# A change to a kernel

A Trainium2 kernel in raw Bass. Each change is traced through the code before it is run; then its result is given, and at the end why.

## The inputs

From the reference program:

~~~python
D_MODEL = 1024
BATCH = 1
SEQ = 256
DEPTH = 2
CHUNK = 64
Q_BLOCK = 128
N_A_LAYERS = DEPTH // 2
N_B_LAYERS = DEPTH - N_A_LAYERS
SSM_GROUP = 16
SSM_GROUPS = D_MODEL // SSM_GROUP
SSM_STATE = 64
DT_MIN = 0.001
DT_MAX = 0.1
N_HEADS = 16
QK_NOPE_DIM = 64
QK_ROPE_DIM = 32
V_HEAD_DIM = 64
Q_LORA_RANK = 256
KV_LORA_RANK = 256
ROPE_THETA = 10000.0
ATTN_SCALE = 1.0 / math.sqrt(QK_NOPE_DIM + QK_ROPE_DIM)
D_FF = ((8 * D_MODEL + 3 * 256 - 1) // (3 * 256)) * 256
EPS = 1e-6
HEAD_DIM = 64
MEM_LEN = 256
MEM_HEADS = 4
MEM_W = MEM_HEADS * HEAD_DIM
MIX_W = D_MODEL
BR_W = MIX_W - MEM_W
A_HEADS = BR_W // HEAD_DIM
B_HEADS = BR_W // (2 * HEAD_DIM)
LORA_W = 64
LORA_A = 64
N_A = DEPTH // 2
N_B = DEPTH - N_A
A_SHIFT = 3 * BR_W + LORA_W + LORA_A
A_IN = A_SHIFT + BR_W + 2 * MEM_W
B_IN = 2 * BR_W + 2 * MEM_W
NORM_EPS = 1e-6
LNX_EPS = 64e-5
_drawn_inputs = setup_inputs
def setup_inputs(seed=0):
    out = dict(first_inputs(seed))
    for name, value in second_inputs(seed + 1).items():
        if name != "x":
            out[name + "_2"] = value
    return out
def setup_inputs(seed=0):
    import zlib
    import numpy as np
    out = dict(_drawn_inputs(seed))
    spreads = {}
    factors = {'norm1_g': 7.839,
     'norm2_g': 2.709,
     's5_lam_re': 200.0,
     's5_b_glu': 8.0,
     'kv_ada_b': 3.423,
     'kv_norm_g': 8.0,
     'kv_a_norm_g': 8.0,
     'k_nope_norm_g': 8.0,
     'k_rope_norm_g': 8.0,
     'mla_q_norm_g': 8.0,
     'mla_q_nope_norm_g': 8.0,
     'mla_q_rope_norm_g': 8.0,
     'mem_norm_2': 8.0,
     'a_lnx_b_2': 22.008,
     'b_lam_k1_2': 25.53,
     'post_norm_2': 2.799,
     'a_w2_2': 8.0,
     'a_a0_2': 8.0,
     'a_a2_2': 3.308,
     'a_k_k_2': 8.0,
     'a_k_a_2': 8.0,
     'a_r_k_2': 2.908,
     'a_lnx_w_2': 8.0,
     'kv_norm_2': 8.0,
     'b_lam_q2_2': 2.921,
     'b_lam_k2_2': 32.109,
     'b_subln_2': 22.161}
    for name, (base, spread) in spreads.items():
        noise = np.random.default_rng([zlib.crc32(name.encode()), seed]).standard_normal(out[name].shape)
        drawn = base * np.exp(spread * noise) if base else spread * noise
        out[name] = __import__('jax').numpy.asarray(drawn.astype(out[name].dtype))
    for name, factor in factors.items():
        out[name] = (out[name] * factor).astype(out[name].dtype)
    return out
~~~

## The kernel

This version passes the check below. Parts that the changes do not touch are left out, as marked.

~~~python
from contextlib import ExitStack
import math
import numpy as np
import concourse.bass as bass
from concourse import mybir
F32 = mybir.dt.float32
I32 = mybir.dt.int32
ALU = mybir.AluOpType
ACT = mybir.ActivationFunctionType
AX_X = mybir.AxisListType.X
P = 128
T = 256
D = 1024
KC = D // P
# ... lines 15 to 25 left out
RKV = RQ = 256
# ... lines 27 to 30 left out
MW = 256
BR = 768
# ... lines 33 to 35 left out
B_IN = 2 * BR + 2 * MW
# ... lines 37 to 44 left out
RING = 4
PANEL = 2048
ARING = 2
# ... lines 48 to 58 left out
MEMORY_STEPS = [("scores", 0), ("scores", 1), ("turn", 0), ("scores", 2), ("values", 0), ("turn", 1),
# ... lines 60 to 68 left out
def shape_constants():
    p = np.arange(P)
    parts = {}
# ... lines 72 to 100 left out
    for l in range(6):
        b = 1 << l
        hi, lo = t[None, :], row[:, None]
# ... lines 104 to 114 left out
    at, cols = {}, 0
    for n, a in parts.items():
        at[n] = (cols, a.shape[1])
        cols += a.shape[1]
    return at, np.concatenate([np.asarray(a, np.float32) for a in parts.values()], axis=1)
# ... lines 120 to 134 left out
    at, counts = {}, []
# ... lines 136 to 142 left out
def blocks_kernel(nc, a, constants, out):
    ctx = ExitStack()
    with ctx:
# ... lines 146 to 160 left out
        arena = sb("arena", ARENA)
# ... lines 162 to 165 left out
        def done(name):
            if name not in sems:
                sems[name] = ctx.enter_context(nc.semaphore(name))
            return sems[name]
# ... lines 170 to 183 left out
            def step(self):
                self.n += 1
                self.last = (done(self.name), self.n)
                return done(self.name), 1
            def signals(self, name):
                made[name] = made.get(name, 0) + 1
                self.last = (done(name), made[name])
                return done(name), 1
            def empties(self, key):
                b, n = use[key]
                self.last = (emptied[b], n)
                return emptied[b], 1
        def next_bank(key, pool="a"):
            b = POOLS[pool][turns[pool] % len(POOLS[pool])]
            turns[pool] += 1
            n = bank_uses[b]
            bank_uses[b] += 1
            use[key] = (b, n + 1)
            return emptied[b], n
        def fills(key):
            return filled[use[key][0]], 1
        def filled_at(key):
            b, n = use[key]
            return filled[b], n
        def emptied_at(key):
            b, n = use[key]
            return emptied[b], n
        def bank_of(key):
            return psum[:, use[key][0], :]
# ... lines 213 to 239 left out
        hT3 = hT[:, :].rearrange("p (k t) -> p k t", t=T)
# ... lines 241 to 299 left out
        def ada_slot(i):
            if i < WIDE:
                return ADA_SLOTS[i], ADA_SLOTS[:i + 1].count(ADA_SLOTS[i])
            slot = i % ARING
            earlier = ADA_SLOTS.count(slot)
            return slot, earlier + (i - WIDE) // ARING + 1
        def ada_here(i):
            slot, turn_ = ada_slot(i)
# ... lines 308 to 381 left out
        q_mem = e2(2 * T).rearrange("p (m t) -> p m t", t=T)
# ... lines 383 to 391 left out
        NB = NBR * T
# ... lines 393 to 424 left out
        kT, qT = [tokens(f2(NB)) for _ in range(2)]
        v_sh = f2(2 * BR).rearrange("p (b n) -> p b n", n=BR)
        h_kv = f2(KC * T).rearrange("p (k t) -> p k t", t=T)
        post_gain = f2(D)
        row_sq = f2(D)
        sub_root, sub_rstd = [stat[:, i * 2 * HB:(i + 1) * 2 * HB] for i in range(2)]
        row_ss = f2(2 * 4).rearrange("p (b i) -> p b i", b=2)
        row_rms = f2(3 * 2).rearrange("p (m b) -> p m b", m=3)
        o_sq = tokens(f2(NB))
        mixT = [hT3, f2(KC * T).rearrange("p (k t) -> p k t", t=T)]
# ... lines 435 to 440 stand in the diff
        MIXED = KC - NBR // 2
        ND = 2 * HB
        GATE_PANELS = [3, 4, 5, 7]
        PIECES = [(i, m) for i in GATE_PANELS for m in range(2 * KC)]
        PLAN, at = [], 0
        for what, steps, counts in (("diff", ND + LAG + 1, [2]), ("memory", len(MEMORY_STEPS), [3, 3, 3, 3, 4])):
            for u in range(steps):
                n = counts[u % len(counts)]
                PLAN.append((what, u, PIECES[at:at + n]))
# ... lines 450 to 453 left out
        class MemoryPairs:
# ... lines 455 to 459 left out
            def query(self, p, r):
                return q_mem[r * HD:(r + 1) * HD, p // 2, p % 2 * P:(p % 2 + 1) * P]
# ... lines 462 to 466 left out
            def dst(self, p):
                return mixT[self.l][:, NBR + p // 2, p % 2 * P:(p % 2 + 1) * P]
        memory = MemoryPairs
        UPDATES = [None, ("dn", 0), ("wo1",), ("dn", 1)]
        HEAD_LAG = 2
        head_p = pslots.rearrange("p i t -> p (i t)").rearrange("p (i t) -> p i t", t=3 * P)
        head_t = tslots.rearrange("p i t -> p (i t)").rearrange("p (i t) -> p i t", t=3 * P)
        taken = [0]
        weights = []
        def in_columns(name, w, n_cols, order=None):
# ... lines 477 to 482 stand in the diff
        UNITS = NDN - 1 + DOWN_PANELS * KC // 2
        gate_up_at, down_at = {}, {}
        def down_pairs(q):
            return range(4 * q, min(4 * q + 4, NDN))
        def swiglu_halves(l):
            wg, wu = [a[x][l].rearrange("(k p) n -> p k n", p=P) for x in ("ffn_w_gate", "ffn_w_up")]
            wd = a["ffn_w_down"][l].rearrange("(k p) n -> p k n", p=P)
            for j in range(NDN):
                gate_up_at[l, j] = len(weights)
                for w in (wg, wu):
                    weights.append((w[:, :, j * 256:(j + 1) * 256], (KC, 256), ("p7", l, j) if j else ("gu", l, 1)))
            for i in range(KC // 2):
                for q in range(DOWN_PANELS):
                    ks = [2 * x for x in down_pairs(q)]
                    down_at[l, DOWN_PANELS * i + q] = len(weights)
                    weights.append((wd[:, ks[0]:ks[-1] + 2, i * 256:(i + 1) * 256], (2 * len(ks), 256),
                                    ("half", l, DOWN_PANELS * i + q)))
        def swiglu_weights(l):
# ... lines 501 to 504 left out
            for j in range(NDN + 1):
                if j < NDN:
                    for w in (wg, wu):
                        weights.append((w[:, :, j * 256:(j + 1) * 256], (KC, 256), ("gu", l, 2 * j + 1)))
                if j:
                    weights.append((wd[j - 1], (2, D), ("down", l, j - 1) if j < NDN else ("dn", l, 3)))
# ... lines 511 to 538 left out
        order = list(range(2 * RING))
        uses = [[] for _ in places]
        place, turn, before = [], [], []
        for i, (_, _, key) in enumerate(weights):
# ... lines 543 to 550 left out
        def slot(i):
            shape = weights[i][1]
            return places[place[i]][:, 0:shape[0] * shape[1]].rearrange("p (k n) -> p k n", n=shape[1])
        def landed_at(i):
            return panel_landed[place[i]], 16 * turn[i]
# ... lines 556 to 585 left out
        def _(eng):
            pe = Program("tensor")
            def mm(dst, w, x, first=True, last=True):
                return eng.matmul(dst, w, x, start=first, stop=last)
            def panel():
                i = taken[0]
                taken[0] += 1
                return slot(i), (panel_landed[place[i]], 16 * turn[i])
# ... lines 594 to 632 left out
            def ada_panels(first, n):
                for i in range(first, first + n):
                    blk, ks = ADA_PANELS[i]
                    m = ada_width(blk)
                    slot, _ = ada_slot(i)
# ... lines 638 to 780 left out
            def own_inputs(kh, r):
                eng.wait_ge(*next_bank(("y5", kh, r), "b"))
                for x in range(4):
                    for k4 in range(4):
                        g = 32 * kh + 8 * k4 + 2 * x + r
                        eng.matmul(y5_at(kh, r, k4, x), U[:, g, :], toep4[:, :, g, :], start=x == 0, stop=False,
                                   skip_group_check=True)
# ... lines 788 to 850 left out
            def mean_of_sum(key, pool="a"):
                eng.wait_ge(*next_bank(key, pool))
                eng.wait_ge(done("square_sums"), SUMS.index(key) + 1)
# ... lines 854 to 863 left out
            def spread_rstd(key):
                eng.wait_ge(done("rstd_columns"), COLUMN_NORMS.index(key) + 1)
# ... lines 866 to 869 left out
            def project(name, x, n_cols, chunks=KC, ready=None, pool="a", order=None):
                order = order or range((n_cols + 255) // 256)
                for i in order:
                    m = min(256, n_cols - 256 * i)
                    w, landed = panel()
                    eng.wait_ge(*landed)
                    key = (*name, i) if isinstance(name, tuple) else (name, i)
                    eng.wait_ge(*next_bank(key, pool))
                    ps = bank_of(key).rearrange("p (m t) -> p m t", t=T)
                    for j in range(m // P):
                        for k in range(chunks):
                            if ready and i == order[0] and j == 0:
                                eng.wait_ge(done(ready[0]), ready[1] + k + 1)
                            last = mm(ps[:, j, :], w[:, k, j * P:(j + 1) * P], x[:, k, :], k == 0, k == chunks - 1)
                    last.then_inc(*fills(key))
# ... lines 885 to 908 left out
            def swiglu_of_halves(l, h_base):
                g, landed = panel()
                eng.wait_ge(*landed)
                u, landed = panel()
                eng.wait_ge(*landed)
                first_chunks(l, h_base, g, u)
                def multiply(key, w, x, first=True):
                    ps = bank_of(key)
                    for m in range(2):
                        for k in range(KC // 2):
                            last = eng.matmul(ps[:, m * P:(m + 1) * P], w[:, k, m * P:(m + 1) * P], x[:, k, :],
                                              start=first and m == 0 and k == 0, stop=k == KC // 2 - 1,
                                              skip_group_check=True)
                    return last
                lo, hi = slice(0, KC // 2), slice(KC // 2, KC)
                t1, t2, t3, t4 = [h_sums[:, x] for x in range(4)]
                for j in range(1, NDN):
                    g, landed = panel()
                    eng.wait_ge(*landed)
                    u, landed = panel()
                    eng.wait_ge(*landed)
                    n, nth, pool = unit_of(l, j), nth_of(l, j), "ab"[j % 2]
                    s1, s2, s4 = [unit_sums(j)[:, x] for x in range(3)]
# ... lines 932 to 953 left out
                for i in range(KC // 2):
# ... lines 955 to 957 left out
                    px, py = [bank_of(x).rearrange("p (x t) -> p x t", t=P) for x in (dp, dn)]
                    for q in range(DOWN_PANELS):
                        js = down_pairs(q)
                        d = DOWN_PANELS * i + q
                        w, landed = panel()
# ... lines 963 to 965 left out
                        s1, s2, s4 = [down_sums(d)[:, x] for x in range(3)]
                        t1, t2, t4 = [hid_sum(x, js) for x in range(3)]
# ... lines 968 to 985 left out
            def swiglu(l, h_base, extra):
                dn_free = [next_bank(("dn", l, i), "b") for i in range(4)]
                dn = [bank_of(("dn", l, i)).rearrange("p (m t) -> p m t", t=T) for i in range(4)]
                def down(j):
                    w, landed = panel()
# ... lines 991 to 1004 left out
                for j in range(NDN):
                    g, landed = panel()
                    eng.wait_ge(*landed)
                    u, landed = panel()
# ... lines 1009 to 1023 left out
            def attend(at, steps):
# ... lines 1025 to 1038 left out
                def values(p):
# ... lines 1040 to 1043 left out
                    for kb in range(2):
                        for r in range(2):
                            last = eng.matmul(ps[r * HD:(r + 1) * HD, 0:P], at.value(p, r, kb),
                                              at.turned[:, p % 2, r, kb * P:(kb + 1) * P], start=kb == 0, stop=kb == 1,
                                              skip_group_check=True)
                    last.then_inc(*fills(key))
                for u in steps:
                    what, p = MEMORY_STEPS[u]
# ... lines 1052 to 1071 left out
            def memory_kv(l):
                project(("k_mem", l), memn[l], MW, ready=("memn_ready", KC * l), pool="b")
                w, landed = panel()
                eng.wait_ge(*landed)
# ... lines 1076 to 1103 left out
            w, landed = panel()
            eng.wait_ge(*landed)
# ... lines 1106 to 1126 left out
            for name, x, width, pool in (("kv", latent[0], 4 * P, "a"), ("q1", latent[1], 4 * DQK, "b")):
                if name == "q1":
                    eng.wait_ge(*emptied_at("cqT"))
                for hh in range(2):
                    w, landed = panel()
                    eng.wait_ge(*landed)
# ... lines 1133 to 1142 left out
            vw, landed = panel()
            eng.wait_ge(*landed)
# ... lines 1145 to 1170 left out
            for t in range(H1 + HEAD_LAG + 1):
                if t < H1:
                    eng.wait_ge(*next_bank(("s1", t)))
                    ps = bank_of(("s1", t))
                    mm(ps[:, 0:P], qh[0:DQK + 2, t, 0:P], kh[0:DQK + 2, t, 0:P])
                    mm(ps[:, P:3 * P], qh[0:DQK + 2, t, P:T], kh[0:DQK + 2, t, :]).then_inc(*fills(("s1", t)))
# ... lines 1177 to 1199 left out
            w, landed = panel()
            eng.wait_ge(*landed)
# ... lines 1202 to 1261 left out
            BESIDE = {1: ("k_tok", k7, con7("eye64")), 2: ("v_tok", v7, con7("centre"))}
            for l in range(1, 6):
                for g in range(NU // 8):
# ... lines 1265 to 1274 left out
                    if l in BESIDE:
                        tok, src, to = BESIDE[l]
# ... lines 1277 to 1429 left out
            for k in range(NBR):
                eng.wait_ge(done("mixed"), KC - NBR + k // 2 + 1)
                for i in range(2):
                    ps = bank_of(("out", 0, i)).rearrange("p (m t) -> p m t", t=T)
                    for j in range(2):
                        last = eng.matmul(ps[:, j, :], out0[i][0][:, k, j * P:(j + 1) * P], mixT[0][:, k, :],
                                          start=False, stop=k == NBR - 1, skip_group_check=True)
                    if k == NBR - 1:
                        last.then_inc(*fills(("out", 0, i)))
            for i in range(2, 4):
# ... lines 1440 to 1442 left out
                for j in range(2):
                    for k in range(KC):
                        last = mm(ps[:, j, :], out0[i][0][:, k, j * P:(j + 1) * P], mixT[0][:, k, :], k == 0, k == KC - 1)
# ... lines 1446 to 1450 left out
            for i in range(2):
                w, landed = panel()
                eng.wait_ge(*landed)
                key = ("k_sh", i)
                eng.wait_ge(*next_bank(key))
                ps = bank_of(key).rearrange("p (m t) -> p m t", t=T)
                for k in range(KC):
                    eng.wait_ge(done("raw_kv"), k + 1)
                    for j in range(2):
                        last = eng.matmul(ps[:, j, :], w[:, k, j * P:(j + 1) * P], hT3[:, k, :], start=k == 0 and j == 0,
                                          stop=k == KC - 1, skip_group_check=True)
                    if i == 1 and k == 3:
# ... lines 1463 to 1478 stand in the diff
            mm(ps[:, 0:2], ones, columns2[:, 32:34]).then_inc(*fills("lam2"))
            for i in range(3):
                eng.wait_ge(*emptied_at(("v_sh", i)))
                eng.wait_ge(*emptied_at(("b_in", i)))
            def diff_steps(steps):
                for u in steps:
                    if u < ND:
                        h, b = u // 2, u % 2
                        for c in range(2):
                            r = slice(c * HD, (c + 1) * HD)
                            eng.wait_ge(*next_bank(("ds", u, c)))
                            ps = bank_of(("ds", u, c))
                            mm(ps[:, 0:P * (b + 1)], qT[r, h, b * P:(b + 1) * P], kT[r, h, 0:P * (b + 1)])\
                                .then_inc(*fills(("ds", u, c)))
                    if LAG <= u < ND + LAG:
# ... lines 1494 to 1497 left out
                        for kb in range(w % 2 + 1):
                            last = eng.transpose(ps[:, kb, :], both[:, w % SLOTS, 0, kb * P:(kb + 1) * P], ident)
                        last.then_inc(*fills(("dpt", w)))
                    if u > LAG:
# ... lines 1502 to 1505 left out
                        for kb in range(w % 2 + 1):
                            last = mm(ps[:, 0:P], v_sh[:, kb, w // 2 * P:(w // 2 + 1) * P], tslots2[:, w % 4, kb * P:(kb + 1) * P],
# ... lines 1508 to 1510 left out
            def gate_piece(i, m):
                if m == 0:
                    gate_w[i], landed = panel()
                    eng.wait_ge(*landed)
                    eng.wait_ge(*next_bank(("b_in", i), "gates"))
# ... lines 1516 to 1518 left out
                if m == 2 * KC - 1:
                    last.then_inc(*fills(("b_in", i)))
# ... lines 1521 to 1563 left out
            for i in range(4):
                w, landed = panel()
                eng.wait_ge(*landed)
# ... lines 1567 to 1583 left out
        def _(sp):
# ... lines 1585 to 1617 left out
            def load(i):
# ... lines 1619 to 1630 left out
                if place[i] >= RING:
                    key = weights[i][2]
                    sp.wait_ge(*filled_at(("gt", 3) if key[1] == 0 else ("s1", H1 - 1)))
                sp.dma_start(slot(i), weights[i][0]).then_inc(panel_landed[place[i]], 16)
# ... lines 1635 to 1648 left out
            for i in range(4):
                sp.wait_ge(done("result_ready"), i + 1)
                sp.dma_start(out[0][i // 2 * P:(i // 2 + 1) * P, i % 2 * 512:i % 2 * 512 + 512],
                             out_rows[:, i // 2, i % 2 * 512:i % 2 * 512 + 512]).then_inc(done("out_written"), 16)
            sp.wait_ge(done("out_written"), 16 * 4)
        @block.vector
        def _(eng):
            v = Program("vector")
            V = nc.vector
            def tt(dst, x, y, op):
                return V.tensor_tensor(dst, x, y, op)
# ... lines 1660 to 1664 left out
            def ada_panel():
# ... lines 1666 to 1669 left out
                slot, turn_ = ada_slot(i)
                eng.wait_ge(ada_landed[slot], 16 * turn_)
# ... lines 1672 to 1684 left out
            def ada_bias(blk):
                to, n = ada_place(blk)
# ... lines 1687 to 1759 left out
            tt(skip, con5("same_channel")[:, 0:P5].unsqueeze(1).to_broadcast([P, 8, P5]),
               cols("s5_d", 0, 8).unsqueeze(2).to_broadcast([P, 8, P5]), ALU.mult).then_inc(*v.signals("skip_ready"))
# ... lines 1762 to 1772 left out
            tt(small[:, 15, :], small[:, 15, :], small[:, 16, :], ALU.subtract).then_inc(*v.step())
# ... lines 1774 to 1777 left out
            for m in (1, 2, 4):
# ... lines 1779 to 1788 left out
                tt(powr[:, m + 1:2 * m + 1, :], q[0], q[1], ALU.subtract).then_inc(*v.step())
# ... lines 1790 to 1797 left out
            tt(scaled[0], q[0], q[1], ALU.subtract).then_inc(*v.step())
# ... lines 1799 to 1801 left out
            def products(js, ks, x, y, op, dst, half):
# ... lines 1803 to 1806 left out
                for t, (pw, co) in zip(q, (x, y)):
                    tt(t, pw[:, ks, js].rearrange("p k j -> p j k").unsqueeze(3).to_broadcast([P, n, L5, P5]),
                       co[:, js, :].unsqueeze(2).to_broadcast([P, n, L5, P5]), ALU.mult).then_inc(*v.step())
                eng.wait_ge(*v.last)
                return V.tensor_tensor(dst, q[0], q[1], op)
            def input_powers(b, parts=(0, 1)):
# ... lines 1813 to 1821 left out
                if 1 in parts:
                    products(js, k8, (scaled[1], b0), (scaled[0], b1), ALU.subtract, dst[:, 1], 1).then_inc(*v.signals("ab_ready"))
            k9 = slice(1, L5 + 1)
            c0, c1 = ct[:, 0], ct[:, 1]
            def output_powers(b):
                js = slice(b * BJ, (b + 1) * BJ)
                products(js, k9, (powr, c0), (powi, c1), ALU.add, ca_re[:, js], 0).then_inc(*v.signals("ca_ready"))
                products(js, k9, (powr, c1), (powi, c0), ALU.subtract, ca_im[:, js], 1).then_inc(*v.signals("ca_ready"))
# ... lines 1830 to 1874 left out
            for c in range(1, C5 - 1):
# ... lines 1876 to 1883 left out
                tt(rows5[:, c - 1:c + 1, :].rearrange("p i (e j) -> p e i j", j=J5), step4,
                   st[:, c, :, :].unsqueeze(1).to_broadcast([P, 2, 2, J5]), ALU.mult).then_inc(*v.step())
                turned5 = v.last
                if u < 6 * BJ // 2:
                    if u % 3 < 2:
                        pw, co = (x, y)[u % 3]
                        tt(q[u % 3], pw[:, k9, js].rearrange("p k j -> p j k").unsqueeze(3).to_broadcast([P, 2, L5, P5]),
                           co[:, js, :].unsqueeze(2).to_broadcast([P, 2, L5, P5]), ALU.mult).then_inc(*v.step())
# ... lines 1892 to 1910 left out
            for i in range(4):
                eng.wait_ge(*emptied_at(("glu", i)))
                for m in range(2):
                    k = 2 * i + m
                    tt(sq3[:, k, :], sq3[:, k, :], hT3[:, k, :], ALU.mult).then_inc(*v.step())
# ... lines 1916 to 1935 left out
            def combine_tokens(l, h_base):
                eng.wait_ge(done("h_ready"), h_base + KC)
                b11, b12, b21, b22 = [hT3[:, k:k + KC // 2, t:t + P] for k in (0, KC // 2) for t in (0, P)]
                t1, t2, t3, t4 = [h_sums[:, x] for x in range(4)]
                tt(t1, b12, b11, ALU.subtract).then_inc(*v.signals("tokens_combined"))
                one = v.last
# ... lines 1942 to 1946 left out
            def combine_weights(l, j, part):
                lo, hi = slice(0, KC // 2), slice(KC // 2, KC)
                at, n = gate_up_at[l, j], unit_of(l, j)
                g, u = slot(at), slot(at + 1)
                s1, s2, s4 = [unit_sums(j)[:, x] for x in range(3)]
# ... lines 1952 to 1963 left out
            def combine_down(l, d):
# ... lines 1965 to 1967 left out
                s1, s2, s4 = [down_sums(d)[:, x, 0:n] for x in range(3)]
# ... lines 1969 to 1976 left out
                one = v.last
# ... lines 1978 to 1983 left out
            def combine_hidden(l, js):
                h = hid_pair(js)
                b11, b12, b21, b22 = [h[:, :, r, t:t + P] for r in range(2) for t in (0, P)]
                t1, t2, t4 = [hid_sum(x, js) for x in range(3)]
                eng.wait_ge(*hid_done[0])
                tt(t1, b12, b11, ALU.subtract).then_inc(*v.signals("tokens_combined"))
                one = v.last
# ... lines 1991 to 2013 left out
            def swiglu_of_halves(l, h_base, behind):
# ... lines 2015 to 2025 left out
                for j in range(1, NDN):
                    nth, two = nth_of(l, j), slice(2 * j, 2 * j + 2)
# ... lines 2028 to 2062 left out
                    tt(hid[:, two, :], hid[:, two, :], up, ALU.mult).then_inc(*v.step())
                    hid_done[0] = v.last
                combine_hidden(l, [NDN - 1])
                def down_outputs(i):
                    dp, dn = ("dp", l, i), ("dn", l, i)
                    px, py = [bank_of(x).rearrange("p (x t) -> p x t", t=P) for x in (dp, dn)]
# ... lines 2069 to 2071 left out
                    tt(u2[:, 1], px[:, 1], u2[:, 0], ALU.add).then_inc(*v.step())
                    eng.wait_ge(*v.last)
                    tt(u3[:, 0], px[:, 2], u2[:, 1], ALU.add).then_inc(*v.step())
                    three = v.last
                    tt(u3[:, 1], px[:, 3], u2[:, 1], ALU.add).then_inc(*v.step())
                    four = v.last
                    eng.wait_ge(*three)
                    tt(out1[:, half_1], px[:, 3], u3[:, 0], ALU.add).then_inc(*v.empties(dp))
                    eng.wait_ge(*filled_at(dn))
                    tt(out1[:, half_0], py[:, 2], u3[:, 0], ALU.add).then_inc(*v.step())
                    tt(out0[:, half_0], py[:, 0], u2[:, 0], ALU.add).then_inc(*v.step())
                    eng.wait_ge(*four)
                    tt(out0[:, half_1], py[:, 1], u3[:, 1], ALU.add).then_inc(*v.empties(dn))
# ... lines 2085 to 2112 left out
            def attend(at, steps):
# ... lines 2114 to 2122 left out
                for u in steps:
                    what, p = MEMORY_STEPS[u]
# ... lines 2125 to 2192 left out
            def turn(x, n, b, tells=None):
# ... lines 2194 to 2199 left out
                tt(x4[:, :, 0, :], t[1][:, :, 0, :], t[0][:, :, 1, :], ALU.subtract).then_inc(*v.step())
# ... lines 2201 to 2224 left out
            for b in range(2):
                x = k_tok1[:, b, :, 0:DN]
                eng.wait_ge(*v.last)
                tt(x, x, head_ss[:, 0, b, 0:H1].unsqueeze(2).to_broadcast([P, H1, DN]), ALU.mult).then_inc(*v.step())
# ... lines 2229 to 2260 left out
            for t in range(H1 + HEAD_LAG + 1):
                if t < H1:
                    eng.wait_ge(*filled_at(("s1", t)))
# ... lines 2264 to 2267 left out
                if 1 <= t <= H1:
                    h = t - 1
                    eng.wait_ge(*emptied_at(("s1", h)))
# ... lines 2271 to 2310 left out
            tt(a9, bank_of(("a_in", A_ORDER[0])).rearrange("p (m t) -> p m t", t=T),
               rstd.unsqueeze(1).to_broadcast([P, 2, T]), ALU.mult).then_inc(*v.empties(("a_in", A_ORDER[0])))
# ... lines 2313 to 2337 left out
            tt(at7, cum7, sig7, ALU.subtract).then_inc(*v.signals("cum_ready"))
# ... lines 2339 to 2406 left out
            for i in range(3):
                key, two = ("bonus", i), slice(2 * i, 2 * i + 2)
                eng.wait_ge(*filled_at(key))
                tt(flat(v7[:, two, :]), flat(v7[:, two, :]), bank_of(key), ALU.mult).then_inc(*v.empties(key))
# ... lines 2411 to 2458 left out
            def memory_gate(l):
                at = memory(l)
                eng.wait_ge(*emptied_at(("o", at.name, MEMORY_PAIRS - 1)))
                for c in range(NBR, KC):
                    tt(mixT[l][:, c, :], mixT[l][:, c, :], gateT[:, c, :], ALU.mult).then_inc(*v.signals("mixed"))
# ... lines 2464 to 2468 left out
            for i in range(2):
                scale_tokens(1, i)
                for pair in ((0,), (1, 2))[i]:
                    two = slice(2 * pair, 2 * pair + 2)
                    eng.wait_ge(*v.last)
                    tt(hT3[:, two, :], yT7[:, two, :], v7[:, two, :], ALU.add).then_inc(*v.signals("mixed"))
# ... lines 2475 to 2484 left out
                    .then_inc(*v.signals("lam_products"))
            subln = columns2[:, 37:38]
            ts(subln, col("b_subln_2", 0), 1.0 - LAM_INIT, None, ALU.mult).then_inc(*v.empties(("ms_out", 0)))
            inverse_root(("ms", 5))
            scale_chunks(h_kv, cols("kv_norm_2", 0, KC), "h_scaled")
            for i in range(2):
                eng.wait_ge(*filled_at(("k_sh", i)))
                ps = bank_of(("k_sh", i)).rearrange("p (m t) -> p m t", t=T)
# ... lines 2493 to 2498 stand in the diff
            eng.wait_ge(*v.last)
            ts(minus_lam, minus_lam, -LAM_INIT, None, ALU.add).then_inc(*v.step())
            eng.wait_ge(done("alibi_landed"), 16)
            def diff_steps(steps):
                for u in steps:
                    if u < ND:
                        h, b = u // 2, u % 2
                        w = P * (b + 1)
                        if u >= SLOTS:
                            eng.wait_ge(*filled_at(("dpt", u - SLOTS)))
                        for c in range(2):
                            x = both[:, u % SLOTS, c, 0:w]
# ... lines 2511 to 2515 left out
                        V.tensor_reduce(soft2[:, 0:2, u], both[:, u % SLOTS, :, 0:w], AX_X, ALU.max, negate=True)\
                            .then_inc(*v.signals("max_diff"))
                    if 1 <= u <= ND:
# ... lines 2519 to 2524 left out
                        x = both[:, u % SLOTS, :, 0:w]
# ... lines 2526 to 2529 left out
            def scale_heads(i):
                key, two = ("rstd_o", i), slice(2 * i, 2 * i + 2)
# ... lines 2532 to 2534 left out
            def gate_heads(i):
                two = slice(2 * i, 2 * i + 2)
                eng.wait_ge(done("gate_ready"), i + 1)
                eng.wait_ge(*emptied_at(("rstd_o", i)))
                tt(mixT[1][:, two, :], mixT[1][:, two, :], gateT[:, two, :], ALU.mult).then_inc(*v.signals("mixed"))
# ... lines 2540 to 2574 left out
        def _(eng):
            s = Program("scalar")
            def act(dst, x, f, **k):
                return eng.activation(dst, x, f, **k)
# ... lines 2579 to 2639 left out
            def take_columns(blk):
                eng.wait_ge(*filled_at(("ada", blk)))
                to, n = ada_place(blk)
# ... lines 2643 to 2720 left out
            def squares(r, ahead=lambda pair: None):
                for pair in range(4):
# ... lines 2723 to 2725 left out
                    else:
                        key = UPDATES[r]
                        if key[0] == "dn" and key[1] in HALVED:
                            eng.wait_ge(done("down_added"), KC * HALVED.index(key[1]) + 2 * pair + 2)
# ... lines 2730 to 2747 left out
            def shift(dst, layer, which, base):
                for k in range(KC):
                    eng.wait_ge(done("h_scaled"), base + k + 1)
                    act(dst[:, k, :], dst[:, k, :], ACT.Identity, bias=ada_cols(layer, which)[:, k:k + 1])\
                        .then_inc(*s.signals("h_ready"))
            def swiglu_of_halves(l):
# ... lines 2754 to 2758 left out
                for j in range(1, NDN):
                    nth, two = nth_of(l, j), slice(2 * j, 2 * j + 2)
# ... lines 2761 to 2765 left out
                    act(hid[:, two, 0:P], ps, ACT.Silu).then_inc(*s.empties(p1))
                    eng.wait_ge(*emptied_at(p5))
                    act(hid[:, two, P:T], hid[:, two, P:T], ACT.Silu).then_inc(*s.signals("silu_ready"))
# ... lines 2769 to 2782 left out
            def attend(at, steps, panels=()):
                for u in steps:
                    what, p = MEMORY_STEPS[u]
# ... lines 2786 to 2820 left out
            for pair in range(4):
                two = slice(2 * pair, 2 * pair + 2)
                act(flat(mem_sq[:, two, :]), flat(memT[:, two, :]), ACT.Square).then_inc(*s.signals("mem_squares"))
            eng.wait_ge(*filled_at(("ms", 2)))
            parts = [(("kva", b), 0, RKV, b) for b in range(2)] + [(("kva", b), RKV, RKV + DR, 2 + b) for b in range(2)]
# ... lines 2826 to 2895 left out
            for t in range(H1 + HEAD_LAG):
                if t < H1:
                    if t >= 4:
                        eng.wait_ge(*filled_at(("pt1", t - 4)))
                    for u, lo, hi in ((2 * t, 0, P), (2 * t + 1, P, 3 * P)):
                        eng.wait_ge(done("max_mla"), 2 * t + 2)
                        act(head_p[:, t % 4, lo:hi], bank_of(("s1", t))[:, lo:hi], ACT.Exp, bias=soft[:, 0, u:u + 1],
                            accum_out=soft[:, 1, u:u + 1]).then_inc(*(s.empties(("s1", t)) if lo else s.step()))
# ... lines 2904 to 2957 left out
            for i in A_ORDER[10:]:
                eng.wait_ge(*filled_at(("a_in", i)))
                for c in (2 * i, 2 * i + 1):
                    if c in (25, 26):
                        ps = bank_of(("a_in", i))[:, c % 2 * T:(c % 2 + 1) * T]
                        act(q_mem[:, c - 25, :], ps, ACT.Copy).then_inc(*(s.empties(("a_in", i)) if c % 2 else s.step()))
# ... lines 2964 to 3018 left out
            output(0)
            for pair in range(4):
                for k in (2 * pair, 2 * pair + 1):
                    eng.wait_ge(done("post_added"), k + 1)
                    act(hT3[:, k, :], xT3[:, k, :], ACT.Identity, scale=cols("kv_norm_2", 0, KC)[:, k:k + 1])\
                        .then_inc(*s.signals("raw_kv"))
                two = slice(pair * 2 * T, (pair + 1) * 2 * T)
                act(sq[:, two], xT[:, two], ACT.Square).then_inc(*s.signals("squares"))
# ... lines 3027 to 3044 stand in the diff
            def diff_steps(steps, panels):
                for u in steps:
                    if LAG <= u < ND + LAG:
                        w = u - LAG
                        eng.wait_ge(*filled_at(("dpt", w)))
                        ps = bank_of(("dpt", w))
                        if w >= 4:
                            eng.wait_ge(*filled_at(("do", w - 4)))
                        n = P * (w % 2 + 1)
                        act(tslots2[:, w % 4, 0:n], ps[:, 0:n], ACT.Copy).then_inc(*s.empties(("dpt", w)))
                    for i in panels:
                        take_panel(i)
                    if u < ND:
                        eng.wait_ge(done("max_diff"), u + 1)
                        for c in range(2):
                            x = both[:, u % SLOTS, c, 0:P * (u % 2 + 1)]
                            act(x, x, ACT.Exp, bias=soft2[:, c, u:u + 1], accum_out=sums2[:, c, u:u + 1])\
                                .then_inc(*s.signals("exp_diff"))
                    if u > LAG:
# ... lines 3064 to 3066 left out
                        act(mixT[1][:, w // 2, w % 2 * P:(w % 2 + 1) * P], ps[:, 0:P], ACT.Copy)\
                            .then_inc(*s.empties(("do", w)))
            def gate_pair(i):
                x = flat(gateT[:, 2 * i:2 * i + 2, :])
                eng.wait_ge(*emptied_at(("b_in", GATE_PANELS[i])))
                act(x, x, ACT.Silu).then_inc(*s.signals("gate_ready"))
            for what, u, pieces in PLAN:
# ... lines 3074 to 3076 left out
                else:
                    attend(memory(1), [u], panels)
                    if u < 3:
                        two = slice(2 * u, 2 * u + 2)
                        eng.wait_ge(*emptied_at(("do", 4 * u + 3)))
                        act(flat(o_sq[:, two, :]), flat(mixT[1][:, two, :]), ACT.Square).then_inc(*s.signals("o_squares"))
# ... lines 3083 to 3106 left out
        def _(eng):
            g = Program("gpsimd")
            def ada_load(i):
                slot, turn_ = ada_slot(i)
                if slot >= ARING + RING:
                    eng.wait_ge(*filled_at((("w", 3, 1, 1), ("bu", 1), ("bu", 2), ("kern", 1))[slot - ARING - RING]))
                if turn_ > 1:
                    eng.wait_ge(*ada_taken(max(x for x in range(i) if ada_slot(x)[0] == slot)))
                n = ADA_BLOCKS[ADA_PANELS[i][0]][2]
                eng.dma_start(early_slots[slot].rearrange("p (k n) -> p k n", n=n), ada_source[i])\
                   .then_inc(ada_landed[slot], 16)
# ... lines 3118 to 3132 left out
            for m, names in enumerate((("k_nope_norm_g", "k_rope_norm_g"), ("mla_q_nope_norm_g", "mla_q_rope_norm_g"))):
                for name, lo, hi in zip(names, (0, DN), (DN, DQK)):
                    x = a[name] if m == 0 else a[name][0]
                    eng.dma_start(gain_rows[:, m, lo:hi], x.partition_broadcast(P)).then_inc(done("gain_rows_landed"), 16)
# ... lines 3137 to 3146 left out
            for dst in (x7, y7):
                if dst is y7:
                    eng.wait_ge(done("grown_used"), 1)
                G.tensor_copy(dst, eye.unsqueeze(1).to_broadcast([P, NU, CR])).then_inc(*g.signals("eyes_ready"))
# ... lines 3151 to 3176 left out
~~~

## The check

Each version is built for the chip and then run in the instruction-level simulator with its race detector on. The run must end, and the outputs must be finite and agree with the reference within bounds. A version can fail by a data race, a semaphore race, a deadlock, NaN or inf, wrong values, a read of memory that it has not written, or a refusal by the build. The simulator fills memory that was never written with NaN and refuses most reads of bytes that still belong to an earlier tile. The race detector takes semaphore waits and drains, with what follows from them, as order. Queue order serves between TensorE's matmuls and transposes, except in the row-tile case below; on another engine it does not order a compute instruction's write after an earlier compute instruction's read, whatever the distance. It also counts as data races, when nothing orders them, two engines on one PSUM bank and 32-partition quadrant, reads included; two matmuls from different row tiles of one tiling mode into one bank and quadrant; and two Pool instructions in which different Q7 cores both read or both write the same 16 partitions, the cores being counted from each operand's start partition. A wait on an engine's compute instruction covers its earlier compute instructions. Most reads of SBUF or PSUM bytes last written under another tensor's name are refused, padding included.

## Change 1, to the kernel above

~~~diff
--- before.py
+++ after.py
@@ -435,6 +435,18 @@
         both = f2(SLOTS * 2 * T).rearrange("p (s c t) -> p s c t", c=2, t=T)
         out_rows = f2(2 * D).rearrange("p (b d) -> p b d", d=D)
         HALVES = [(slice(r, r + HD), slice(HD - r, 2 * HD - r)) for r in (0, HD)]
+        kv_sums = mixT[1][:, :, :].rearrange("p k t -> p (k t)").rearrange("p (x k t) -> p x k t", x=4, t=P)
+        in_sums = out_rows[:, :, :].rearrange("p b d -> p (b d)").rearrange("p (x k t) -> p x k t", x=4, t=P)
+        late_sums = both[:, :, :, :].rearrange("p s c t -> p (s c t)").rearrange("p (b x k t) -> p b x k t", b=2, x=3, t=P)
+        late_parts = row_sq.rearrange("p (b x t) -> p b x t", b=2, t=P)
+        LATE = [("v_sh", 1), ("v_sh", 2)] + [("b_in", i) for i in (0, 1, 2, 6)]
+        LATE_ORDER = ["tokens_kv", 0, "tokens_in", 1, 2, 3, 4, 5]
+        late_at = {}
+        def late_done(what, n=4):
+            return 4 * LATE_ORDER.index(what) + n
+        def split(x):
+            lo, hi = slice(0, KC // 2), slice(KC // 2, KC)
+            return x[:, lo, 0:P], x[:, lo, P:2 * P], x[:, hi, 0:P], x[:, hi, P:2 * P]
         A_ORDER = [9, 3, 4, 5, 0, 1, 2, 6, 7, 8, 10, 11, 12, 13, 14]
         SHIFTED = [[c for c in (2 * i, 2 * i + 1) if c < A_SHIFT // P] for i in range(15)]
         B_FIRST = [0, 1, 2, 6]
@@ -477,6 +489,7 @@
             rows_ = w.rearrange("(k p) n -> p k n", p=P)
             for i in order or range((n_cols + 255) // 256):
                 m = min(256, n_cols - 256 * i)
+                late_at[(*name, i)] = len(weights)
                 weights.append((rows_[:, :, 256 * i:256 * i + m], (rows_.shape[1], m), (*name, i)))
         HALVED = (1,)
         DOWN_PANELS = 3
@@ -1463,16 +1476,40 @@
                         mean_of_sum(("ms", 5))
                 last.then_inc(*fills(key))
             project("k_sh", h_kv, BR, ready=("h_scaled", 5 * KC), order=[2])
-            for i in range(3):
+            w, landed = panel()
+            eng.wait_ge(*landed)
+            eng.wait_ge(*next_bank(("v_sh", 0)))
+            ps = bank_of(("v_sh", 0)).rearrange("p (b n) -> p b n", n=256)
+            for b in range(2):
+                for k in range(KC):
+                    last = mm(ps[:, b, :], h_kv[:, k, b * P:(b + 1) * P], w[:, k, :], k == 0, k == KC - 1)
+            last.then_inc(*fills(("v_sh", 0)))
+            for n, key in enumerate(LATE):
                 w, landed = panel()
                 eng.wait_ge(*landed)
-                eng.wait_ge(*next_bank(("v_sh", i)))
-                ps = bank_of(("v_sh", i)).rearrange("p (b n) -> p b n", n=256)
-                for b in range(2):
-                    for k in range(KC):
-                        last = mm(ps[:, b, :], h_kv[:, k, b * P:(b + 1) * P], w[:, k, :], k == 0, k == KC - 1)
-                last.then_inc(*fills(("v_sh", i)))
-            project("b_in", hT3, B_IN, ready=("h_scaled", 6 * KC), order=B_FIRST)
+                eng.wait_ge(*next_bank(("parts", n)))
+                eng.wait_ge(*next_bank(key, "b"))
+                px, py = [bank_of(x).rearrange("p (x t) -> p x t", t=P) for x in (("parts", n), key)]
+                w11, w12, w21, w22 = split(w)
+                c1, c2, c4 = [late_sums[:, n % 2, x] for x in range(3)]
+                if key[0] == "v_sh":
+                    x11, x21, x12, x22 = split(h_kv)
+                    s1, s2, s3, s4 = [kv_sums[:, x] for x in range(4)]
+                    pairs = [(x11, w11), (s2, c2), (s1, c1), (s3, w12), (x12, w21), (s4, w22), (x22, c4)]
+                else:
+                    x11, x12, x21, x22 = split(hT3)
+                    t1, t2, t3, t4 = [in_sums[:, x] for x in range(4)]
+                    pairs = [(w11, x11), (c2, t2), (c1, t1), (w12, t3), (w21, x21), (c4, x22), (w22, t4)]
+                for at, (left, right) in enumerate(pairs):
+                    if at == 1:
+                        eng.wait_ge(done("late_combined"), late_done(n))
+                    to = px[:, at, :] if at < 4 else py[:, at - 4, :]
+                    for k in range(KC // 2):
+                        last = eng.matmul(to, left[:, k, :], right[:, k, :], start=at % 4 == 0 and k == 0,
+                                          stop=k == KC // 2 - 1, skip_group_check=True)
+                    if at == 3:
+                        last.then_inc(*fills(("parts", n)))
+                last.then_inc(*fills(key))
             eng.wait_ge(done("lam_products"), 2)
             eng.wait_ge(*next_bank("lam2"))
             ps = bank_of("lam2")
@@ -2493,6 +2530,67 @@
                 tt(kT[:, 2 * i:2 * i + 2, :], ps, rstd.unsqueeze(1).to_broadcast([P, 2, T]), ALU.mult)\
                     .then_inc(*v.empties(("k_sh", i)))
             scale_chunks(hT3, cols("pre_norm_2", KC, KC), "h_scaled")
+            def combine_late(n):
+                key = LATE[n]
+                w11, w12, w21, w22 = split(slot(late_at[key]))
+                c1, c2, c4 = [late_sums[:, n % 2, x] for x in range(3)]
+                eng.wait_ge(*landed_at(late_at[key]))
+                by_rows = key[0] == "v_sh"
+                tt(c1, w12, w11 if by_rows else w22, ALU.subtract if by_rows else ALU.add)\
+                    .then_inc(*v.signals("late_combined"))
+                one = v.last
+                tt(w12, w22 if by_rows else w11, w12, ALU.subtract).then_inc(*v.signals("late_combined"))
+                eng.wait_ge(*one)
+                if by_rows:
+                    tt(c2, w22, c1, ALU.subtract).then_inc(*v.signals("late_combined"))
+                else:
+                    tt(c2, c1, w11, ALU.subtract).then_inc(*v.signals("late_combined"))
+                eng.wait_ge(*v.last)
+                tt(c4, w21, c2, ALU.subtract).then_inc(*v.signals("late_combined"))
+            def take_late(n):
+                key = LATE[n]
+                px, py = [bank_of(x).rearrange("p (x t) -> p x t", t=P) for x in (("parts", n), key)]
+                first, two = late_parts[:, n % 2, 0], late_parts[:, n % 2, 1]
+                sums_ = late_parts[:, n % 2, 2:4]
+                if key[0] == "v_sh":
+                    dst = v_sh[:, :, key[1] * 256:(key[1] + 1) * 256]
+                else:
+                    dst = qT[:, 2 * key[1]:2 * key[1] + 2, :] if key[1] < 3 else q_mem
+                eng.wait_ge(done("late_copied"), n + 1)
+                tt(two, px[:, 1], first, ALU.add).then_inc(*v.step())
+                eng.wait_ge(*v.last)
+                tt(sums_, px[:, 2:4], two.unsqueeze(1).to_broadcast([P, 2, P]), ALU.add).then_inc(*v.step())
+                eng.wait_ge(*v.last)
+                tt(dst[:, 1, P:T], px[:, 2], sums_[:, 1], ALU.add).then_inc(*v.empties(("parts", n)))
+                eng.wait_ge(*filled_at(key))
+                for b, at in ((0, P), (1, 0)):
+                    tt(dst[:, b, at:at + P], py[:, 1 + b], sums_[:, b], ALU.add).then_inc(*v.step())
+                tt(dst[:, 0, 0:P], py[:, 0], first, ALU.add).then_inc(*v.empties(key))
+            eng.wait_ge(*v.last)
+            h11, h21, h12, h22 = split(h_kv)
+            s1, s2, s3, s4 = [kv_sums[:, x] for x in range(4)]
+            tt(s1, h21, h22, ALU.add).then_inc(*v.signals("late_combined"))
+            one = v.last
+            tt(s3, h11, h21, ALU.subtract).then_inc(*v.signals("late_combined"))
+            eng.wait_ge(*one)
+            tt(s2, s1, h11, ALU.subtract).then_inc(*v.signals("late_combined"))
+            eng.wait_ge(*v.last)
+            tt(s4, h12, s2, ALU.subtract).then_inc(*v.signals("late_combined"))
+            combine_late(0)
+            h11, h12, h21, h22 = split(hT3)
+            t1, t2, t3, t4 = [in_sums[:, x] for x in range(4)]
+            tt(t1, h12, h11, ALU.subtract).then_inc(*v.signals("late_combined"))
+            one = v.last
+            tt(t3, h22, h12, ALU.subtract).then_inc(*v.signals("late_combined"))
+            eng.wait_ge(*one)
+            tt(t2, h22, t1, ALU.subtract).then_inc(*v.signals("late_combined"))
+            eng.wait_ge(*v.last)
+            tt(t4, h21, t2, ALU.subtract).then_inc(*v.signals("late_combined"))
+            combine_late(1)
+            for n in range(len(LATE)):
+                take_late(n)
+                if n + 2 < len(LATE):
+                    combine_late(n + 2)
             minus_lam = columns2[:, 36:37]
             eng.wait_ge(*emptied_at("lam2"))
             stt(minus_lam, columns2[:, 34:35], -1.0, columns2[:, 35:36], ALU.mult, ALU.add).then_inc(*v.step())
@@ -3027,18 +3125,20 @@
             root(("ms", 5))
             eng.wait_ge(*filled_at(("k_sh", 2)))
             act(flat(kT[:, 4:6, :]), bank_of(("k_sh", 2)), ACT.Copy).then_inc(*s.empties(("k_sh", 2)))
-            for i in range(3):
-                eng.wait_ge(*filled_at(("v_sh", i)))
-                ps = bank_of(("v_sh", i)).rearrange("p (b n) -> p b n", n=256)
-                act(v_sh[:, :, i * 256:(i + 1) * 256], ps, ACT.Copy).then_inc(*s.empties(("v_sh", i)))
+            eng.wait_ge(*filled_at(("v_sh", 0)))
+            ps = bank_of(("v_sh", 0)).rearrange("p (b n) -> p b n", n=256)
+            act(v_sh[:, :, 0:256], ps, ACT.Copy).then_inc(*s.empties(("v_sh", 0)))
+            for n in range(len(LATE)):
+                eng.wait_ge(*filled_at(("parts", n)))
+                if n > 1:
+                    eng.wait_ge(*emptied_at(LATE[n - 2]))
+                act(late_parts[:, n % 2, 0], bank_of(("parts", n))[:, 0:P], ACT.Copy).then_inc(*s.signals("late_copied"))
             def take_panel(i):
                 key, two = ("b_in", i), slice(2 * i, 2 * i + 2)
                 dst = (qT[:, two, :] if i < 3 else gateT[:, 2 * i - 6:2 * i - 4, :] if i < 6 else q_mem if i == 6
                        else gateT[:, NBR:, :])
                 eng.wait_ge(*filled_at(key))
                 act(flat(dst), bank_of(key), ACT.Copy).then_inc(*s.empties(key))
-            for i in B_FIRST:
-                take_panel(i)
             eng.wait_ge(*filled_at("lam2"))
             ps = bank_of("lam2")
             act(columns2[:, 34:36], ps[:, 0:2], ACT.Exp).then_inc(*s.empties("lam2"))
~~~

### Trace

1. Hunks in order.
 - Setup: `kv_sums` views `mixT[1]`, `in_sums` views `out_rows`, `late_sums` views `both` and `late_parts` views `row_sq`. It adds `LATE` (6 keys), `LATE_ORDER`, `late_done` and `split`.
 - `in_columns`: records `late_at`.
 - Tensor: `v_sh` 0 stays plain. `v_sh` 1, 2 and `b_in` 0, 1, 2, 6 become seven half products each, in a pool "a" bank (`parts`) and a pool "b" bank (key).
 - Vector: adds `combine_late`, `take_late`, token sums and a driver loop, with semaphore `late_combined`.
 - Scalar: drops the copies of those six panels and adds a `parts` copy with `late_copied`.

2. Shapes. `mixT[1]` has 8*256 = 2048 elements, which is 4*4*128. `out_rows` has 2*1024 = 2048, the same. `row_sq` has 1024 = 2*4*128. `both` has SLOTS*512 and must equal 2*3*4*128 = 3072, so SLOTS must be 6. The line setting SLOTS is left out.

3. Algebra for `v_sh`. The left side is h transposed: A11=x11, A21=x21, A12=x12, A22=x22.
 - `s1`=A21+A22, `s2`=s1-A11, `s3`=A11-A21, `s4`=A12-s2.
 - `c1`=w12-w11, `w12`:=w22-w12, `c2`=w22-c1, `c4`=w21-c2, which is the negated T4.
 - px = P1, P6, P5, P7 and py = P2, P3, -P4.
 - `two`=P1+P6. `sums_`[0]=two+P5 and `sums_`[1]=two+P7.
 - dst[1,P:]=sums1+P5, dst[0,P:]=sums0+P3, dst[1,0:P]=sums1-P4, dst[0,0:P]=P1+P2. This is the Winograd form, correct.

4. Algebra for `b_in`. The left side is w transposed, so A21=w12 and A12=w21. `c1`=w12+w22, `c2`=c1-w11, `w12`:=w11-w12 and `c4`=w21-c2. The tokens give t1=h12-h11, t3=h22-h12, t2=h22-t1 and t4=h21-t2. The pairs match P1, P6, P5, P7, P2, P3, -P4. The values come out right when the instructions act in order.

5. Counts of `late_combined`. The Vector program issues tokens_kv (1 to 4), combine 0 (5 to 8), tokens_in (9 to 12), combine 1 (13 to 16), then combine 2 to 5 (to 32). `late_done(0)` = 4*1+4 = 8, `late_done(1)` = 16, `late_done(2)` = 20 and `late_done(5)` = 32. All agree.

6. Does PE read operands early? At `at == 0` it reads `x11`, `w11` before the `late_combined` wait. For n=0, `h_kv` is covered by the preceding `project("k_sh", ..., ready=("h_scaled", 5 * KC))`. For n=2, `hT3` is covered by the earlier wait for 16, which includes tokens_in. `w11` is covered by `landed`, and Vector writes only `w12` of the slot, whose bytes are disjoint.

7. PSUM. Each bank starts with `start` only at `at % 4 == 0 and k == 0`. Later column groups find the bits clear and overwrite, then accumulate, which is one of the two idioms the Trainium skill's PSUM page gives for groups in disjoint columns. The Scalar read of px[0] is followed by `late_copied`, which Vector awaits before reading that bank. PE's next use of either bank waits on `emptied`. py[:,3] is never read. Each Vector operation takes one PSUM input.

8. Reuse of `late_parts` and `late_sums` at n+2. Scalar waits `emptied_at(LATE[n - 2])` before rewriting `first`, and Vector's own rewrite of `two` and `sums_` follows `late_copied` n+1, so it inherits that order. `combine_late(n + 2)` rewrites c1, c2, c4 after `take_late(n)` waited `filled_at(key)`. PE had awaited `late_done(n)` before that fill, so both PE's and Vector's earlier accesses are finished. Closed.

9. Is there a deadlock? Combine 1 comes before take 0, and needs only its panel landed. Take n needs PE n, which needs combine n, already issued. Scalar for n needs take n-2. The chain is acyclic in the printed lines. The load gating is left out.

10. Inside `combine_late`, take n=0. Instruction X: `tt(c1, w12, w11 ..., ALU.subtract)` reads `w12` in the slot. Then `one = v.last`. Instruction Y: `tt(w12, w22 if by_rows else w11, w12, ALU.subtract)` writes those same bytes. Is a wait between them? The printed order is X, Y, then `eng.wait_ge(*one)`. The wait stands after Y, before c2, where it serves only the read of `c1`.

11. Can anything else order Y after X's read? `eng.wait_ge(*landed_at(...))` comes before X and concerns the DMA. Y has no wait and no drain in front of it. Both are Vector instructions, and queue order does not order a write after an earlier read there under this check's rule. The Trainium skill's VectorE page says its per-op DRAIN is a start-to-start gap, not a data-visibility fence, so it supplies no semaphore order either. X reads all [128, 4, 128] of `w12` and Y writes all of it. The pair is unordered.

12. Later trips. For n=2 (`b_in` 0) X reads `w12` and `w22`, and Y writes `w12`: the same pair. n=5 repeats it. The token sums differ: t3 and s3 write fresh buffers and nothing overwrites a just-read input, so they need no such wait.

13. Remaining places. `kv_sums` over `mixT[1]` is overwritten by Scalar's "do" copies only after PE has passed all late products. `both` is rewritten by Vector in `diff_steps`, after its `filled_at` for the last key. Earlier users of `row_sq` and `out_rows` are partly left out. The score products wait `emptied_at(("b_in", i))` for i below 3, now signalled by Vector after all of its writes.

14. Weighing. Algebra, counts, banks and reuse hold. The write of `w12` directly behind the Vector read of it has no wait, on every schedule and in all six trips. The simulated values would probably be right, so the expected failure is a race report at the first `combine_late`.

Verdict before the run: it fails with a data race (chance of passing: 17 in 100).

### Result

The version passed the check. It also gave the right result on a Trainium2 chip.

## Why change 1 passed

A near version failed with a data race:

~~~text
RaceCondition: Single-core race (core 0)
READ(arena) without proper synchronization with prior op WRITE(arena) which is DVE instruction #965, but this READ is only synchronized with DVE instructions through #964.
[cut]
~~~

From that version to this one:

~~~diff
--- before.py
+++ after.py
@@ -2567,4 +2567,5 @@
                     tt(dst[:, b, at:at + P], py[:, 1 + b], sums_[:, b], ALU.add).then_inc(*v.step())
                 tt(dst[:, 0, 0:P], py[:, 0], first, ALU.add).then_inc(*v.empties(key))
+            eng.wait_ge(*v.last)
             h11, h21, h12, h22 = split(h_kv)
             s1, s2, s3, s4 = [kv_sums[:, x] for x in range(4)]
~~~

The easiest place to break is the first token sum. `scale_chunks(h_kv, ...)` writes `h_kv` on Vector, and `tt(s1, h21, h22, ALU.add)` reads it on Vector. The waits in between do not cover that write: the loop before `scale_chunks(hT3, ...)` waits only for `("k_sh", 0)` and `("k_sh", 1)`, whose matmuls read `hT3`. Panel 2, which does read `h_kv`, is copied by Scalar.

The added `eng.wait_ge(*v.last)` stands directly before `h11, h21, h12, h22 = split(h_kv)`. A wait on an engine's compute instruction covers its earlier compute instructions, so all of `h_kv` and `hT3` is finished.

The near version lacks only that line. Its message names an arena read synchronised through DVE #964 but not with write #965. The read is that of `h_kv` in the first token sum. Which chunk #965 is cannot be told from the printed lines; the first chunk, read in `h21`, would fit if #964 is the last write before the scaling. Later `hT3` reads come after `eng.wait_ge(*one)` and would be covered. The rule comes from the message and the check's text. On a chip the near version was not run; the Trainium skill's VectorE page reports that one intervening DVE op removed the stale read, and several stand here.

For the `w12` rewrite, the pass shows the detector accepts it; the printed rule does not explain why. The VectorE page describes a pipeline flush after each DVE op but adds that a next op that is not held starts earlier, so it does not settle the matter; the chip result was correct.

The trace in hindsight. Steps 10 to 12, and step 14 after them, took `tt(w12, w22 if by_rows else w11, w12, ALU.subtract)` behind the read in `tt(c1, w12, ...)` as a certain race. They applied the check's sentence on writes after reads literally; the run contradicts that use of it. No printed line settles why: the second instruction also reads `w12` itself, which may matter, not run.

Step 11 is right that the DRAIN supplies no semaphore order. But the VectorE page's warning there is about a read after a write, whereas this pair is a write after a read, so the warning is no evidence that this pair fails.

No step visited the added `eng.wait_ge(*v.last)` before `split(h_kv)`. Step 6 asked only whether PE reads `h_kv` early. Listing Vector's waits between `scale_chunks(h_kv, ...)` and `tt(s1, h21, h22, ALU.add)` would have shown the real read-after-write risk and the line that closes it. The algebra and the counts up to 32 recount correctly.

To carry over. When Vector gains a read of data that Vector itself scaled and only TensorE read before, find a wait that covers the last scaling write. Do not use the warning on same-engine reads after writes as evidence about an in-place write after a read.
